# A change to a kernel

A Trainium2 kernel in Tile. Each change is traced through the code before it is run; then its result is given, and at the end why.

## The inputs

From the reference program:

~~~python
D_MODEL = 1024
BATCH = 1
SEQ = 1024
DEPTH = 1
N_ATTN_HEADS = 4
ATTN_HEAD_DIM = 64
ATTN_V_DIM = 2 * ATTN_HEAD_DIM
ATTN_QK_WIDTH = N_ATTN_HEADS * 2 * ATTN_HEAD_DIM
ATTN_WIDTH = N_ATTN_HEADS * ATTN_V_DIM
ROPE_THETA = 10000.0
Q_BLOCK = 128
CONV_WIDTH = 512
CONV_SIZE = 3
PEER_HEADS = 8
PEER_N_KEYS = 128
PEER_N_EXPERTS = PEER_N_KEYS * PEER_N_KEYS
PEER_HALF_DIM = 128
PEER_TOPK = 16
TOKEN_CHUNK = 128
NORM_EPS = 1e-6
IN_SIZES = (ATTN_QK_WIDTH, ATTN_QK_WIDTH, ATTN_WIDTH, CONV_WIDTH, CONV_WIDTH, CONV_WIDTH, D_MODEL, D_MODEL)
IN_WIDTH = 2 * ATTN_QK_WIDTH + ATTN_WIDTH + 3 * CONV_WIDTH + 2 * D_MODEL
kernel_name = "hybrid_diffattn_shortconv_peer_block"
_drawn_inputs = setup_inputs
def setup_inputs(seed: int = 0) -> dict:
    key = jax.random.key(seed)
    ks = jax.random.split(key, 20)
    f32 = jnp.float32
    n = lambda k, shape, sc: jax.random.normal(k, shape, f32) * sc
    return {
        "x": n(ks[0], (BATCH, SEQ, D_MODEL), 1.0),
        "attn_norm_w": 1.0 + n(ks[1], (DEPTH, D_MODEL), 0.01),
        "w_in": n(ks[2], (DEPTH, D_MODEL, IN_WIDTH), D_MODEL ** -0.5),
        "lambda_q1": n(ks[3], (DEPTH, ATTN_HEAD_DIM), 0.1),
        "lambda_k1": n(ks[4], (DEPTH, ATTN_HEAD_DIM), 0.1),
        "lambda_q2": n(ks[5], (DEPTH, ATTN_HEAD_DIM), 0.1),
        "lambda_k2": n(ks[6], (DEPTH, ATTN_HEAD_DIM), 0.1),
        "subln_w": 1.0 + n(ks[7], (DEPTH, ATTN_V_DIM), 0.01),
        "conv_w": n(ks[8], (DEPTH, CONV_SIZE, CONV_WIDTH), CONV_SIZE ** -0.5),
        "w_proj_attn": n(ks[9], (DEPTH, ATTN_WIDTH, D_MODEL), ATTN_WIDTH ** -0.5),
        "w_proj_conv": n(ks[10], (DEPTH, CONV_WIDTH, D_MODEL), CONV_WIDTH ** -0.5),
        "w_out": n(ks[11], (DEPTH, D_MODEL, D_MODEL), D_MODEL ** -0.5),
        "ffn_norm_w": 1.0 + n(ks[12], (DEPTH, D_MODEL), 0.01),
        "w_query": n(ks[13], (DEPTH, D_MODEL, PEER_HEADS * 2 * PEER_HALF_DIM), D_MODEL ** -0.5),
        "sub_keys": n(ks[14], (DEPTH, PEER_HEADS, 2, PEER_N_KEYS, PEER_HALF_DIM), PEER_HALF_DIM ** -0.5),
        "expert_u": n(ks[15], (DEPTH, PEER_N_EXPERTS, D_MODEL), D_MODEL ** -0.5),
        "expert_v": n(ks[16], (DEPTH, PEER_N_EXPERTS, D_MODEL), PEER_HEADS ** -0.5),
        "final_norm_w": 1.0 + n(ks[17], (D_MODEL,), 0.01),
    }
def setup_inputs(seed=0):
    import zlib
    import numpy as np
    out = dict(_drawn_inputs(seed))
    spreads = {}
    factors = {'attn_norm_w': 2.833,
     'lambda_q1': 12.741,
     'lambda_q2': 64.0,
     'subln_w': 40.488,
     'ffn_norm_w': 28.192,
     'final_norm_w': 33.034,
     'lambda_k1': 3.14}
    for name, (base, spread) in spreads.items():
        noise = np.random.default_rng([zlib.crc32(name.encode()), seed]).standard_normal(out[name].shape)
        drawn = base * np.exp(spread * noise) if base else spread * noise
        out[name] = __import__('jax').numpy.asarray(drawn.astype(out[name].dtype))
    for name, factor in factors.items():
        out[name] = (out[name] * factor).astype(out[name].dtype)
    return out
~~~

## The kernel

This version passes the check below. Parts that the changes do not touch are left out, as marked.

~~~python
from contextlib import ExitStack
import numpy as np
import concourse.bass as bass
import concourse.tile as tile
from concourse import mybir
from concourse._compat import with_exitstack
from concourse.masks import make_identity
F32 = mybir.dt.float32
BF16 = mybir.dt.bfloat16
F32R = mybir.dt.float32r
I32 = mybir.dt.int32
U32 = mybir.dt.uint32
AF = mybir.ActivationFunctionType
ALU = mybir.AluOpType
AX = mybir.AxisListType
PSUM = bass.MemoryType.PSUM
P = 128
S = 1024
D = 1024
NT = S // P
KD = D // P
GROUPS = ((0, 2), (2, 4), (6, 2))
DENSE = 1
GB = GROUPS[DENSE][1] * P
NB = GROUPS[DENSE][1]
B0 = GROUPS[DENSE][0]
ATILES = [t for g, (t0, n) in enumerate(GROUPS) if g != DENSE for t in range(t0, t0 + n)]
NH = 4
DH = 64
HM = 2 * NH
CW = 512
CT = CW // P
PH = 8
NK = 128
TOPK = 16
EPS = 1e-6
LAMBDA_INIT = 0.2
NEG = -3.0e38
KB = 2
NE = PH * TOPK
UVT = 5
# ... lines 42 to 50 stand in the diff
POOL_EVERY = (2, 2, 4, 4)
W_HOW = "pava"
TLS = True
ATT = ((8, 2), (6, 2), (4, 1))
@with_exitstack
def block_kernel(ctx, tc, x, wqkv, wcols, wpr, wo, wq, skT, uv, uT, an_w, fn_w, fin_w, sub_w,
                 conv_w, lq1, lk1, lq2, lk2, cosT, sinT, out):
    nc = tc.nc
    V, A, PL, PE, SP = nc.vector, nc.scalar, nc.gpsimd, nc.tensor, nc.sync
    left, right = ExitStack(), ExitStack()
    ctx.callback(left.close)
    ctx.callback(right.close)
    def pool(name, bufs=1, stack=None, **kw):
        return (stack or left).enter_context(tc.tile_pool(name=name, bufs=bufs, **kw))
    def rpool(name, bufs=1, stack=None):
        return (stack or right).enter_context(tc.tile_pool(name=name, bufs=bufs, side="right"))
    def pspool(name, bufs, stack):
        return pool(name, bufs, stack, space=PSUM)
    const = pool("const")
    tiny = pool("tiny", 4)
    idxp = pool("idxp", len(ATILES))
    dram = pool("dram", space=bass.MemoryType.DRAM)
    h_d = dram.tile([S, D], F32, name="h_d")
    hn_d = dram.tile([S, D], F32, name="hn_d")
    sc_d = dram.tile([S, 2 * PH * NK], F32, name="sc_d")
    xT_d = dram.tile([P, KD, S], F32, name="xT_d")
    kT_d = dram.tile([NH, P, 2, S], F32, name="kT_d")
    v_d = dram.tile([NH, P, NT, P], F32, name="v_d")
    hnT_d = dram.tile([P, KD, GB], F32, name="hnT_d")
# ... lines 80 to 84 left out
    iota = const.tile([P, NK], F32, name="iota")
    PL.iota(iota, pattern=[[1, NK]], base=0, channel_multiplier=0, allow_small_or_imprecise_dtypes=True)
    nlam = const.tile([P, 1], F32, name="nlam")
    def rows_bcast(pl, src, n, name):
        t = pl.tile([P, n], F32, name=name)
        SP.dma_start(out=t, in_=bass.AP(tensor=src.tensor, offset=src.offset, ap=[[0, P], [1, n]]))
        return t
    with ExitStack() as st:
# ... lines 93 to 96 left out
        for i in range(2):
            V.scalar_tensor_tensor(ltmp, lv[2 * i], 1.0, lv[2 * i + 1], op0=ALU.mult, op1=ALU.mult,
                                   accum_out=lsum[:, i:i + 1])
# ... lines 100 to 103 left out
    pro = ExitStack()
# ... lines 105 to 107 left out
    SP.dma_start(out=subw, in_=sub_w)
    V.tensor_scalar(subw, subw, 0.5 * (1.0 - LAMBDA_INIT), None, op0=ALU.mult)
    cw_t = pcon.tile([P, CT, 3], F32, name="cw_t")
    SP.dma_start(out=cw_t, in_=conv_w)
    cos_t = pcon.tile([P, NT, DH], F32, name="cos_t")
    SP.dma_start(out=cos_t, in_=cosT.rearrange("(n p) d -> p n d", p=P))
    sin_t = pcon.tile([P, NT, DH], F32, name="sin_t")
    SP.dma_start(out=sin_t, in_=sinT.rearrange("(n p) d -> p n d", p=P))
    halo = pcon.tile([P, len(GROUPS), KD, 2], F32, name="halo")
    zedge = pcon.tile([P, CT, 1], F32, name="zedge")
    ps = {}
    gens = []
    def start(gen, us):
        gens.append([gen, us, us])
        return gens[-1]
    def tick(us):
        for g in list(gens):
            g[1] -= us
            while g in gens and g[1] <= 0:
                g[1] += g[2]
                if next(g[0], "end") == "end":
                    gens.remove(g)
    def drain(g):
        if g in gens:
            gens.remove(g)
            for _ in g[0]:
                pass
# ... lines 135 to 140 left out
    def norm_rows(src, w_b, dst, junk, tag):
        ss = tiny.tile([P, 1], F32, name=f"ss_{tag}", tag=f"ss_{tag}")
        A.activation(junk, src, AF.Square, accum_out=ss)
        r = rstd_of(ss, D, 1, tag)
        V.scalar_tensor_tensor(dst, src, r, w_b, op0=ALU.mult, op1=ALU.mult)
    def four_transposes(dst, srcs):
        pt = ps['g'].tile([P, 4, P], F32, name="pt", tag="g")
        for k, s in enumerate(srcs):
            PE.transpose(out=pt[:, k, :], in_=s, identity=ident)
        A.copy(out=dst, in_=pt)
        tick(0.25)
    def transposes(src, dst, t0):
        for k0 in range(0, KD, 4):
            four_transposes(dst[:, k0:k0 + 4, t0:t0 + P],
                            [src[:, (k0 + k) * P:(k0 + k + 1) * P] for k in range(4)])
    def unit(wp, src, c):
        t = wp.tile([P, 2048], F32, name="w", tag="w")
        SP.dma_start(out=t, in_=src)
        return t.rearrange("p (k c) -> p k c", c=c)
    def units_k(wp, src, n):
        u = [unit(wp, src[n, i], 512) for i in range(2)]
        return [u[k // 4][:, k % 4, :] for k in range(KD)]
    def gemm(pd, lhs, rhs, us=0.853):
        n = len(lhs)
        for i in range(n):
            PE.matmul(pd, lhsT=lhs[i], rhs=rhs[i], start=i == 0, stop=i == n - 1)
        tick(us * n)
    def kts(t, sl):
        return [t[:, k, sl] for k in range(t.shape[1])]
    def row(wk, name):
        return wk.tile([P, D], F32, name=name, tag="row")
    def half(wk, name, n=512):
        return wk.tile([P, n], F32, name=name, tag="half")
    def rope(wk, pq, c, s):
        n = DH // 2
        pv = pq.rearrange("p (h d) -> p h d", d=DH)
        a, b = (half(wk, f"rope_{i}", pq.shape[1]) for i in "ab")
        av, bv = (t.rearrange("p (h d) -> p h d", d=DH) for t in (a, b))
        if len(c.shape) == 4:
            pv, av, bv = (t.rearrange("p (i m) d -> p i m d", m=2) for t in (pv, av, bv))
        V.tensor_tensor(out=av, in0=pv, in1=c, op=ALU.mult)
        V.tensor_tensor(out=bv[..., :n], in0=pv[..., n:], in1=s[..., :n], op=ALU.mult)
        V.tensor_tensor(out=bv[..., n:], in0=pv[..., :n], in1=s[..., n:], op=ALU.mult)
        V.tensor_add(a, a, b)
        return a.rearrange("p (h d) -> p h d", d=DH)
    def hm_transposes(st, dst):
        for h0 in range(0, st.shape[1], 4):
            four_transposes(dst[:, h0:h0 + 4, :],
                            [st[:, h0 + k].rearrange("p a d -> p (a d)") for k in range(4)])
    def stacked(wk, name, n=HM):
        t = wk.tile([P, D], F32R, name=name, tag="row")[:, :n * 2 * DH]
        return t.rearrange("p (h a d) -> p h a d", a=2, d=DH)
    def keys_values(xA):
        with ExitStack() as st:
            ps["g"] = pspool("ps_kv", 8, st)
# ... lines 196 to 294 stand in the diff
            wk = pool("convw", 5, stack=st)
            for ct in range(CT):
                if ct % 2 == 0:
                    wb, wc, wx = (unit(wring, wcols[2 * j + ct // 2], 256) for j in range(3))
                cs = slice((ct % 2) * P, (ct % 2 + 1) * P)
                z = wk.tile([P, n + 2], F32, name="z", tag="z", bufs=2)
                pc = ps['g'].tile([P, n], F32, name="pc", tag="g")
                gemm(pc, kts(wc, cs), allk)
                c = half(wk, "c", n)
                A.copy(out=c, in_=pc)
                px = ps['g'].tile([P, n], F32, name="px", tag="g")
                gemm(px, kts(wx, cs), allk)
                V.tensor_mul(z[:, 1:n + 1], px, c)
                if g == 0:
                    V.memset(z[:, 0:1], 0.0)
                else:
                    V.tensor_copy(out=z[:, 0:1], in_=zedge[:, ct, :])
                if g < len(GROUPS) - 1:
                    ph = ps['g'].tile([P, 4], F32, name="ph", tag="g")
                    for j, w in enumerate((wc, wx)):
                        gemm(ph[:, 2 * j:2 * j + 2], kts(w, cs), kts(halo[:, g], slice(0, 2)), 0.1)
                    hh = tiny.tile([P, 4], F32, name="hh", tag="hh")
                    V.tensor_copy(out=hh, in_=ph)
# ... lines 318 to 321 left out
                y = half(wk, "y", n)
                V.tensor_scalar(y, z[:, 0:n], cw_t[:, ct, 0:1], None, op0=ALU.mult)
                V.scalar_tensor_tensor(y, z[:, 1:n + 1], cw_t[:, ct, 1:2], y, op0=ALU.mult, op1=ALU.add)
                V.scalar_tensor_tensor(y, z[:, 2:n + 2], cw_t[:, ct, 2:3], y, op0=ALU.mult, op1=ALU.add)
                pb = ps['g'].tile([P, n], F32, name="pb", tag="g")
                gemm(pb, kts(wb, cs), allk)
                V.scalar_tensor_tensor(uTc[:, ct, :], pb, 0.5, y, op0=ALU.mult, op1=ALU.mult)
    def merge(n, wring, xT, j, src, mT):
        allk = kts(xT, slice(0, n))
        with ExitStack() as st:
            wk = pool("mrgw", 3, stack=st)
            for dt in range(KD):
                if dt % 4 == 0:
                    wp = unit(wring, wpr[j, dt // 4], 512)
                if dt % 2 == 0:
                    wg = unit(wring, wcols[6 + 4 * j + dt // 2], 256)
                pg = ps['g'].tile([P, n], F32, name="pg", tag="g")
                gemm(pg, kts(wg, slice((dt % 2) * P, (dt % 2 + 1) * P)), allk)
                sg = half(wk, "sg", n)
                A.activation(sg, pg, AF.Tanh, scale=0.5)
                py = ps['g'].tile([P, n], F32, name="py", tag="g")
                gemm(py, kts(wp, slice((dt % 4) * P, (dt % 4 + 1) * P)), kts(src, slice(0, n)))
                dst = mT[:, dt, :] if j == 1 else sg
                V.scalar_tensor_tensor(dst, sg, 1.0, py, op0=ALU.add, op1=ALU.mult)
                if j == 0:
                    PL.tensor_add(mT[:, dt, :], mT[:, dt, :], sg)
    def mix(t0, nt, keep_hn, wring, mT, hnT):
        with ExitStack() as st:
            wk = pool("mixw", 6, stack=st)
            fn_b = rows_bcast(pool("mixn", stack=st), fn_w, D, "fn_b")
            xts = []
            for i in range(nt):
# ... lines 354 to 364 stand in the diff
                        SP.dma_start(out=h_d[tt * P:(tt + 1) * P, :], in_=xt)
                        hn = row(wk, "hn")
# ... lines 367 to 397 stand in the diff
        V.max_index(out=i16[:, 0:8], in_max=v16[:, 0:8], in_values=vals)
        V.match_replace(out=tmp, in_to_replace=v16[:, 0:8], in_values=vals, imm_value=NEG)
        V.max(out=v16[:, 8:16], in_=tmp)
        V.max_index(out=i16[:, 8:16], in_max=v16[:, 8:16], in_values=tmp)
    def select_gen(small, tt, ev, gw):
        hh = PH // 2
        sh = [P, hh, TOPK, TOPK]
        s3 = [P, hh, TOPK]
        t = small
        for a in range(2):
            sc = t([P, PH, NK], F32, "sc")
            SP.dma_start(out=sc, in_=sc_d[tt * P:(tt + 1) * P, a * PH * NK:(a + 1) * PH * NK]
                         .rearrange("p (h c) -> p h c", c=NK))
            sv, si = t([P, PH, TOPK], F32, "sv"), t([P, PH, TOPK], U32, "si")
            for hp in range(PH):
                top16(t, sc[:, hp, :], NK, sv[:, hp, :], si[:, hp, :])
                yield
            sf = t([P, PH, TOPK], F32, "sf")
            V.tensor_copy(out=sf, in_=si)
            svv = sv.rearrange("p (h q) k -> p h q k", q=2)
            sfv = sf.rearrange("p (h q) k -> p h q k", q=2)
            tv, ti = t(s3, F32, "tv"), t(s3, U32, "ti")
            cd = t(sh, F32, "cd")
            V.tensor_tensor(out=cd, in0=svv[:, :, 0, :].unsqueeze(3).broadcast_to(sh),
                            in1=svv[:, :, 1, :].unsqueeze(2).broadcast_to(sh), op=ALU.add)
            yield
            for h in range(hh):
                top16(t, cd[:, h].rearrange("p a b -> p (a b)"), TOPK * TOPK, tv[:, h, :], ti[:, h, :])
                yield
            for j, (op, n) in enumerate(((ALU.logical_shift_right, 4), (ALU.bitwise_and, 15))):
                pi, pf = t(s3, U32, "pi"), t(s3, F32, "pf")
                V.tensor_scalar(pi, ti, n, None, op0=op)
                V.tensor_copy(out=pf, in_=pi)
                oh = t(sh, F32, "cd")
                V.tensor_tensor(out=oh, in0=pf.unsqueeze(3).broadcast_to(sh),
                                in1=iota[:, :TOPK].unsqueeze(1).unsqueeze(1).broadcast_to(sh), op=ALU.is_equal)
                PL.tensor_tensor(out=oh, in0=oh, in1=sfv[:, :, j, :].unsqueeze(2).broadcast_to(sh), op=ALU.mult)
                V.tensor_reduce(out=ev[j][:, a * 64:(a + 1) * 64].rearrange("p (h k) -> p h k", k=TOPK), in_=oh,
                                axis=AX.X, op=ALU.add)
                yield
            dv = t(s3, F32, "dv")
            V.tensor_tensor(out=dv, in0=tv, in1=tv[:, :, 0:1].broadcast_to(s3), op=ALU.subtract)
            A.activation(tv, dv, AF.Exp)
            zz = t([P, hh], F32, "zz")
            V.tensor_reduce(out=zz, in_=tv, axis=AX.X, op=ALU.add)
            V.reciprocal(out=zz, in_=zz)
            V.tensor_tensor(out=gw[:, a * 64:(a + 1) * 64].rearrange("p (h k) -> p h k", k=TOPK), in0=tv,
                            in1=zz.unsqueeze(2).broadcast_to(s3), op=ALU.mult)
            yield
    def experts_of(small):
        return [small([P, NE], F32, f"e{j}") for j in range(2)]
    def arena(gat):
        free = [gat.tile([P, 2 * D], F32, name="uvt", tag="uvt", bufs=UVT) for _ in range(2)]
        used, made = [0, 0], {}
        def t(shape, dt, name):
            if name not in made:
                n = int(np.prod(shape[1:]))
                b = next(b for b in range(2) if used[b] + n <= 2 * D)
                made[name] = free[b][:, used[b]:used[b] + n]
                used[b] += n
            v = made[name].bitcast(dt)
            names = "abcd"[:len(shape) - 1]
            if len(names) == 1:
                return v
            return v.rearrange(f"p ({' '.join(names)}) -> p {' '.join(names)}",
                               **{x: k for x, k in zip(names, shape[1:])})
        return t
    def select_a(gat, tiles):
        for tt in tiles:
            idx = idxp.tile([P, NE], I32, name="idx", tag="idx")
            gw = idxp.tile([P, NE], F32, name="gw", tag="gw")
            t = arena(gat)
            ev = experts_of(t)
# ... lines 471 to 485 stand in the diff
            for b in range(P // WT):
                buf = wf.tile([P, NK, WT], F32, name="wbuf", tag="wbuf", bufs=1)
                for q in range(0, WT, WQ):
# ... lines 489 to 496 stand in the diff
                        if how == "a":
                            A.activation(o1[:, t, :], iota, AF.Abs, bias=n1[:, tk])
                            A.activation(o1[:, t, :], o1[:, t, :], AF.Relu, scale=nw[:, tk], bias=w[:, tk])
# ... lines 500 to 513 stand in the diff
                yield
            tt, idx, gw = sels[c]
            hn = gat.tile([P, D], F32, name="hng", tag="hng")
            SP.dma_start(out=hn, in_=hn_d[tt * P:(tt + 1) * P, :])
            acc = gat.tile([P, D], F32, name="acc", tag="acc")
            SP.dma_start(out=acc, in_=h_d[tt * P:(tt + 1) * P, :])
# ... lines 520 to 567 stand in the diff
            merge(n, wring, xT, 1, uTc, mT)
# ... lines 569 to 598 stand in the diff
    hp = pool("hp")
    hacc = hp.tile([P, NB, D], F32, name="hacc")
    SP.dma_start(out=hacc, in_=h_d[B0 * P:B0 * P + GB, :].rearrange("(i p) d -> p i d", p=P))
    hh = hp.tile([P, KD, GB], F32R, name="hnh")
    hl = hp.tile([P, KD, GB], F32R, name="hnl")
    with ExitStack() as st:
        hr = pool("hr", 4, stack=st)
        for k in range(0, KD, 2):
            t = hr.tile([P, 2, GB], F32, name="hraw", tag="hraw")
            SP.dma_start(out=t, in_=hnT_d[:, k:k + 2, :])
# ... lines 609 to 615 stand in the diff
        A.copy(out=hi, in_=t)
        lo = dn.tile(shape, F32R, name=f"{tag}l", tag=f"{tag}l", bufs=bufs)
        eng.tensor_sub(lo, t, hi.bitcast(F32))
        return hi, lo
    def passes(ps, lhs, rhs, first, last):
        n = len(lhs)
        for k in range(n):
            for j, (a, b) in enumerate(((0, 0), (0, 1), (1, 0))):
                PE.matmul(ps, lhsT=lhs[k][a], rhs=rhs[k][b],
                          start=first and k == 0 and j == 0, stop=last and k == n - 1 and j == 2)
        tick(0.213 * 3 * n)
    wts = {}
    def expert_in(i):
        b = i // BLK
        if i % BLK == 0:
            wts[b] = dn.tile([P, GB // WT, BLK, WT], F32, name="wt", tag="wt", bufs=1)
            SP.dma_start(out=wts[b], in_=w_d[:, :, i:i + BLK, :].rearrange("c p i t -> p c i t"))
        ur = dn.tile([P, D], F32, name="ur", tag="ur", bufs=2)
        SP.dma_start(out=ur, in_=uT[i])
        u = split(ur, "uh", 2, [P, D], PL)
        z = ps_z.tile([P, GB], F32, name="z", tag="z")
        passes(z, [(u[0][:, k * P:(k + 1) * P], u[1][:, k * P:(k + 1) * P]) for k in range(KD)],
               [(hh[:, k, :], hl[:, k, :]) for k in range(KD)], True, True)
        p = dn.tile([P, GB], F32, name="pr", tag="pr", bufs=1)
        A.activation(p, z, AF.Gelu)
        V.tensor_mul(p.rearrange("p (c t) -> p c t", t=WT), p.rearrange("p (c t) -> p c t", t=WT),
                     wts[b][:, :, i % BLK, :])
        return split(p, "ph", 5, [P, GB], V)
    def expert_v(i):
        vr = dn.tile([P, D], F32, name="vr", tag="vr", bufs=2)
        SP.dma_start(out=vr, in_=uv[i * P:(i + 1) * P, D:])
        return split(vr, "vh", 4, [P, D], V)
    def expert_out(pv, vv):
        for t in range(NB):
            for hf in range(2):
                ds = slice(hf * 512, (hf + 1) * 512)
                ps = ps_v.tile([P, 512], F32, name="pout", tag="v")
# ... lines 653 to 655 left out
    pv, vv = [], []
    for i in range(NK):
        pv.append(expert_in(i))
        if i % BLK == 0 and i:
            expert_out(pv[:BLK], vv)
            pv, vv = pv[BLK:], []
        vv.append(expert_v(i))
    expert_out(pv, vv)
    drain(gather)
# ... lines 665 to 667 left out
        SP.dma_start(out=out[(B0 + t) * P:(B0 + t + 1) * P, :], in_=y)
# ... lines 669 to 678 left out
def kernel(**inputs):
# ... lines 680 to 708 left out
    args = [nc.dram_tensor(k, v.shape, mybir.dt.from_np(v.dtype), kind="ExternalInput").ap() for k, v in arrays.items()]
    args.append(nc.dram_tensor("out_0", (S, D), F32, kind="ExternalOutput").ap())
# ... lines 711 to 714 left out
~~~

## The check

Each version is built for the chip and then run in the instruction-level simulator with its race detector on. The run must end, and the outputs must be finite and agree with the reference within bounds. A version can fail by a data race, a semaphore race, a deadlock, NaN or inf, wrong values, a read of memory that it has not written, or a refusal by the build. The simulator fills memory that was never written with NaN and refuses most reads of bytes that still belong to an earlier tile. Tile gives a tile its slot at its first write; tiles of one tag take their slots in the order in which the code first writes them, while other ready work may be reordered; a deadlock over slots is found when the kernel is built.

## Change 1, to the kernel above

~~~diff
--- before.py
+++ after.py
@@ -42,9 +42,9 @@
 BLK = 4
 WT = 32
 WQ = 8
-GATHER_B = 5.9
-GATHER_A = 8.0
-GATHER_DENSE = 10.4
+GATHER_PRO = (0, 3.0, 6.0)
+GATHER_ATT = 10.0
+GATHER_DENSE = 5.2
 SEL_STEP = 1.5
 W_STEP = 2.6
 LATER = 0
@@ -196,99 +196,156 @@
             wk = pool("kvw", 10, stack=st)
             wp = pool("kvwt", 4, stack=st)
             an_b = rows_bcast(pool("kvn", stack=st), an_w, D, "an_b")
-            wkk = units_k(wp, wqkv, 1)
-            wv = units_k(wp, wqkv, 2)
-            for tt in range(NT):
+            def x_norm(tt):
+                xt = wk.tile([P, D], F32, name="xt", tag="xt", bufs=3)
+                SP.dma_start(out=xt, in_=x[tt * P:(tt + 1) * P, :])
+                xn = row(wk, "xn")
+                norm_rows(xt, an_b, xn, xn, "x")
+                return xn
+            def x_transposes(tt, xn):
                 if tt < GROUPS[0][1]:
                     dst, t0 = xA, tt * P
                 else:
                     dst, t0 = row(wk, "xTs").rearrange("p (k t) -> p k t", t=P), 0
-                xt = row(wk, "xt")
-                SP.dma_start(out=xt, in_=x[tt * P:(tt + 1) * P, :])
-                xn = row(wk, "xn")
-                norm_rows(xt, an_b, xn, xn, "x")
                 transposes(xn, dst, t0)
                 if tt >= GROUPS[0][1]:
-                    SP.dma_start(out=xT_d[:, :, tt * P:(tt + 1) * P], in_=dst)
+                    PL.dma_start(out=xT_d[:, :, tt * P:(tt + 1) * P], in_=dst)
                 for g, (g0, _) in enumerate(GROUPS[1:]):
                     if tt == g0:
                         V.tensor_copy(out=halo[:, g], in_=dst[:, :, 0:2])
-                lhs = kts(dst, slice(t0, t0 + P))
-                pk = ps['g'].tile([P, HM * DH], F32, name="pk", tag="g")
+                return kts(dst, slice(t0, t0 + P))
+            xn = x_norm(0)
+            wkk = units_k(wp, wqkv, 1)
+            wv = units_k(wp, wqkv, 2)
+            lhs = x_transposes(0, xn)
+            for tt in range(NT):
+                pk = ps["g"].tile([P, HM * DH], F32, name="pk", tag="g")
                 gemm(pk, lhs, wkk)
+                if tt < NT - 1:
+                    xn = x_norm(tt + 1)
+                pv = ps["g"].tile([P, NH * P], F32, name="pv", tag="g")
+                gemm(pv, lhs, wv)
                 bc = [t[:, tt, :].unsqueeze(1).broadcast_to([P, HM, DH]) for t in (cos_t, sin_t)]
                 kr = rope(wk, pk, *bc)
                 kst = stacked(wk, "kst")
                 A.copy(out=kst[:, :, 0, :], in_=kr)
                 V.tensor_sub(kst[:, :, 1, :], kr, kst[:, :, 0, :].bitcast(F32))
+                if tt < NT - 1:
+                    lhs = x_transposes(tt + 1, xn)
                 kt = row(wk, "kt").rearrange("p (h t) -> p h t", t=P)
                 hm_transposes(kst.bitcast(F32), kt)
-                pv = ps['g'].tile([P, NH * P], F32, name="pv", tag="g")
-                gemm(pv, lhs, wv)
                 vt = half(wk, "vt").rearrange("p (h e) -> p h e", e=P)
                 A.copy(out=vt, in_=pv.rearrange("p (h e) -> p h e", e=P))
                 for h in range(NH):
-                    SP.dma_start(out=kT_d[h, :, :, tt * P:(tt + 1) * P], in_=kt[:, 2 * h:2 * h + 2, :])
-                SP.dma_start(out=v_d.rearrange("h p n e -> p h n e")[:, :, tt, :], in_=vt)
+                    PL.dma_start(out=kT_d[h, :, :, tt * P:(tt + 1) * P], in_=kt[:, 2 * h:2 * h + 2, :])
+                PL.dma_start(out=v_d.rearrange("h p n e -> p h n e")[:, :, tt, :], in_=vt)
     def attention(t0, nt, wring, xT, aT, rows, kvb):
         n = nt * P
         with ExitStack() as st:
             wk = pool("attw", rows, stack=st)
-            qp = pool("attq", 1, stack=st)
+            hk = pool("atth", 4, stack=st)
+            qp = pool("attq", 2, stack=st)
             kvp = pool("attkv", kvb, stack=st)
             w = units_k(wring, wqkv, 0)
             bc = [t[:, t0:t0 + nt, :].unsqueeze(2).broadcast_to([P, nt, 2, DH]) for t in (cos_t, sin_t)]
-            for h in range(NH):
+            def load_kv(h):
                 kT = kvp.tile([P, 2, S], F32R, name="kT", tag="kT")
                 PL.dma_start(out=kT, in_=kT_d[h])
                 vk = kvp.tile([P, NT, P], F32, name="vk", tag="vk")
                 SP.dma_start(out=vk, in_=v_d[h])
-                pq = ps['g'].tile([P, n], F32, name="pq", tag="g")
+                return kT, vk
+            def queries(h):
+                pq = ps["g"].tile([P, n], F32, name="pq", tag="g")
                 for i in range(nt):
                     gemm(pq[:, i * P:(i + 1) * P], kts(xT, slice(i * P, (i + 1) * P)),
                          [u[:, h * P:(h + 1) * P] for u in w], 0.213)
-                qr = rope(wk, pq, *bc)
+                    if i < nt - 1:
+                        yield
+                qr = rope(hk, pq, *bc)
                 qh, ql = stacked(wk, "qh", 2 * nt), stacked(wk, "ql", 2 * nt)
                 A.activation(qh, qr.unsqueeze(2).broadcast_to([P, 2 * nt, 2, DH]), AF.Copy, scale=DH ** -0.5)
                 for d in range(2):
                     V.scalar_tensor_tensor(ql[:, :, d, :], qr, DH ** -0.5, qh[:, :, d, :].bitcast(F32),
                                            op0=ALU.mult, op1=ALU.subtract)
+                yield
                 qT = qp.tile([P, 2, 2 * nt, P], F32R, name="qT", tag="qT")
                 for j, s in enumerate((qh, ql)):
                     hm_transposes(s.bitcast(F32), qT[:, j])
-                at = half(wk, "at", n).rearrange("p (i e) -> p i e", e=P)
-                ss = tiny.tile([P, nt], F32, name="ss_a", tag="ss_a")
-                for i in range(nt):
-                    pm, rz = [], tiny.tile([P, 2], F32, name="rz", tag="rz")
-                    zs = tiny.tile([P, 2], F32, name="zs", tag="zs")
-                    for m in range(2):
-                        pss = ps['s'].tile([P, S], F32, name="ps", tag="s")
-                        for hf in range(2):
-                            for j in range(2):
-                                PE.matmul(pss[:, hf * 512:(hf + 1) * 512], lhsT=qT[:, j, 2 * i + m, :],
-                                          rhs=kT[:, m, hf * 512:(hf + 1) * 512], start=j == 0, stop=j == 1)
-                        tick(0.853)
-                        nm = tiny.tile([P, 1], F32, name="nm", tag="nm")
-                        V.tensor_reduce(out=nm, in_=pss, axis=AX.X, op=ALU.max, negate=True)
-                        p = row(wk, f"p{m}")
-                        A.activation(p, pss, AF.Exp, bias=nm, accum_out=zs[:, m:m + 1])
-                        pm.append(p)
-                    V.reciprocal(out=rz, in_=zs)
-                    V.scalar_tensor_tensor(rz[:, 1:2], rz[:, 1:2], nlam, zs[:, 0:1], op0=ALU.mult, op1=ALU.mult)
-                    V.scalar_tensor_tensor(pm[0], pm[1], rz[:, 1:2], pm[0], op0=ALU.mult, op1=ALU.add)
-                    dT = row(wk, "dT").rearrange("p (k t) -> p k t", t=P)
-                    transposes(pm[0], dT, 0)
-                    po = ps['g'].tile([P, P], F32, name="po", tag="g")
-                    gemm(po, kts(dT, slice(0, P)), kts(vk, slice(0, P)), 0.213)
-                    A.activation(at[:, i, :], po, AF.Copy, scale=rz[:, 0:1])
-                    jk = tiny.tile([P, P], F32, name="jk", tag="jk", bufs=1)
-                    A.activation(jk, at[:, i, :], AF.Square, accum_out=ss[:, i:i + 1])
+                qs[h] = qT
+            def scores_of(h, i):
+                pss = []
+                for m in range(2):
+                    pt = ps["s"].tile([P, S], F32, name="ps", tag="s")
+                    for hf in range(2):
+                        for j in range(2):
+                            PE.matmul(pt[:, hf * 512:(hf + 1) * 512], lhsT=qs[h][:, j, 2 * i + m, :],
+                                      rhs=kvs[h][0][:, m, hf * 512:(hf + 1) * 512], start=j == 0, stop=j == 1)
+                    tick(0.853)
+                    pss.append(pt)
+                return pss
+            def exps(pss):
+                zs = tiny.tile([P, 2], F32, name="zs", tag="zs")
+                pm = []
+                for m in range(2):
+                    nm = tiny.tile([P, 1], F32, name="nm", tag="nm")
+                    V.tensor_reduce(out=nm, in_=pss[m], axis=AX.X, op=ALU.max, negate=True)
+                    p = row(wk, f"p{m}")
+                    A.activation(p, pss[m], AF.Exp, bias=nm, accum_out=zs[:, m:m + 1])
+                    pm.append(p)
+                return pm, zs
+            def difference(pm, zs):
+                rz = tiny.tile([P, 2], F32, name="rz", tag="rz")
+                V.reciprocal(out=rz, in_=zs)
+                V.scalar_tensor_tensor(rz[:, 1:2], rz[:, 1:2], nlam, zs[:, 0:1], op0=ALU.mult, op1=ALU.mult)
+                V.scalar_tensor_tensor(pm[0], pm[1], rz[:, 1:2], pm[0], op0=ALU.mult, op1=ALU.add)
+                return rz
+            def head_out(h):
+                at, ss = ats[h]
                 r = rstd_of(ss, P, nt, "a")
                 V.tensor_mul(at, at, r.unsqueeze(2).broadcast_to([P, nt, P]))
-                pt = ps['g'].tile([P, n], F32, name="pt", tag="g")
+                yield
+                pt = ps["g"].tile([P, n], F32, name="pt", tag="g")
                 for i in range(nt):
                     PE.transpose(out=pt[:, i * P:(i + 1) * P], in_=at[:, i, :], identity=ident)
                 A.activation(aT[:, h, :], pt, AF.Copy, scale=subw)
+            qs, kvs, ats, side = {}, {0: load_kv(0)}, {}, []
+            def side_step():
+                while side:
+                    if next(side[0], "end") != "end":
+                        return
+                    side.pop(0)
+            for _ in queries(0):
+                pass
+            seq = [(h, i) for h in range(NH) for i in range(nt)]
+            pm, zs = exps(scores_of(0, 0))
+            for k, (h, i) in enumerate(seq):
+                if i == 0:
+                    at = half(hk, "at", n).rearrange("p (i e) -> p i e", e=P)
+                    ats[h] = at, tiny.tile([P, nt], F32, name="ss_a", tag="ss_a")
+                    if h + 1 < NH:
+                        kvs[h + 1] = load_kv(h + 1)
+                        side.append(queries(h + 1))
+                at, ss = ats[h]
+                p0 = pm[0]
+                rz = difference(pm, zs)
+                if nt == 2 or i == nt - 1:
+                    while h + 1 < NH and h + 1 not in qs and i == nt - 1:
+                        side_step()
+                pss = scores_of(*seq[k + 1]) if k + 1 < len(seq) else None
+                dT = row(wk, "dT").rearrange("p (k t) -> p k t", t=P)
+                transposes(p0, dT, 0)
+                if pss:
+                    pm, zs = exps(pss)
+                side_step()
+                po = ps["g"].tile([P, P], F32, name="po", tag="g")
+                gemm(po, kts(dT, slice(0, P)), kts(kvs[h][1], slice(0, P)), 0.213)
+                A.activation(at[:, i, :], po, AF.Copy, scale=rz[:, 0:1])
+                jk = tiny.tile([P, P], F32, name="jk", tag="jk", bufs=1)
+                A.activation(jk, at[:, i, :], AF.Square, accum_out=ss[:, i:i + 1])
+                if i == nt - 1:
+                    side.append(head_out(h))
+            while side:
+                side_step()
     def conv(g, n, wring, xT, uTc):
         allk = kts(xT, slice(0, n))
         with ExitStack() as st:
@@ -354,11 +411,12 @@
                 tt = t0 + i
                 xts.append(row(wk, "xt2"))
                 SP.dma_start(out=xts[i], in_=x[tt * P:(tt + 1) * P, :])
+            later = []
             for j in range(2):
                 w = units_k(wring, wo, j)
                 for i in range(nt):
                     tt, xt = t0 + i, xts[i]
-                    ph = ps['g'].tile([P, 512], F32, name="ph2", tag="g")
+                    ph = ps["g"].tile([P, 512], F32, name="ph2", tag="g")
                     gemm(ph, kts(mT, slice(i * P, (i + 1) * P)), w)
                     V.tensor_add(xt[:, j * 512:(j + 1) * 512], ph, xt[:, j * 512:(j + 1) * 512])
                     if j == 1:
@@ -367,31 +425,39 @@
                         norm_rows(xt, fn_b, hn, hn, "h")
                         if keep_hn:
                             SP.dma_start(out=hn_d[tt * P:(tt + 1) * P, :], in_=hn)
-                        transposes(hn, hnT, i * P)
-    def scores(t0, nt, wring, hnT):
+                        if later:
+                            transposes(*later.pop(0))
+                        later.append((hn, hnT, i * P))
+            transposes(*later.pop(0))
+    def scores(t0, nt, wring, hnT, sk, done):
         with ExitStack() as st:
             wk = pool("scow", 4, stack=st)
-            sk = pool("scok", stack=st).tile([P, 2 * PH, NK], F32, name="sk")
-            SP.dma_start(out=sk, in_=skT)
             n = 2 * P
+            def finish(q, dst, hp):
+                pc = ps["g"].tile([P, 2, NK], F32, name="pcs", tag="g")
+                for i in range(2):
+                    PE.matmul(pc[:, i, :], lhsT=q[:, i * P:(i + 1) * P], rhs=sk[:, hp, :], start=True, stop=True)
+                tick(0.427)
+                s = half(wk, "scs", n).rearrange("p (i c) -> p i c", c=NK)
+                A.copy(out=s, in_=pc)
+                A.dma_start(out=dst[:, :, hp * NK:(hp + 1) * NK], in_=s)
             for i0 in range(0, nt, 2):
+                later = []
                 r0 = (t0 + i0) * P
                 dst = sc_d[r0:r0 + n, :].rearrange("(i p) c -> p i c", p=P)
                 for hp in range(2 * PH):
                     if hp % 2 == 0:
                         w = unit(wring, wq[hp // 2], 256)
-                    pq = ps['g'].tile([P, n], F32, name="pq2", tag="g")
+                    pq = ps["g"].tile([P, n], F32, name="pq2", tag="g")
                     gemm(pq, kts(w, slice((hp % 2) * P, (hp % 2 + 1) * P)),
                          kts(hnT, slice(i0 * P, i0 * P + n)), 0.427)
                     q = half(wk, "qp", n)
                     A.copy(out=q, in_=pq)
-                    pc = ps['g'].tile([P, 2, NK], F32, name="pcs", tag="g")
-                    for i in range(2):
-                        PE.matmul(pc[:, i, :], lhsT=q[:, i * P:(i + 1) * P], rhs=sk[:, hp, :], start=True, stop=True)
-                    tick(0.427)
-                    s = half(wk, "scs", n).rearrange("p (i c) -> p i c", c=NK)
-                    A.copy(out=s, in_=pc)
-                    SP.dma_start(out=dst[:, :, hp * NK:(hp + 1) * NK], in_=s)
+                    if later:
+                        finish(*later.pop(0))
+                    later.append((q, dst, hp))
+                finish(*later.pop(0))
+                done(i0)
     def top16(small, vals, n, v16, i16):
         tmp = small([P, n], F32, f"tk{n}")
         V.max(out=v16[:, 0:8], in_=vals)
@@ -471,15 +537,28 @@
             yield from select_gen(t, tt, ev, gw)
             V.scalar_tensor_tensor(idx, ev[0], float(NK), ev[1], op0=ALU.mult, op1=ALU.add)
             sels.append((tt, idx, gw))
-    def weights_gen(small, wf):
+    chosen, sels = [], []
+    state = {"sel": []}
+    def select_b(t, tiles):
+        for tt in tiles:
+            ev = [state["wfe"].tile([P, NE], F32, name=f"e{j}", tag=f"e{j}", bufs=2) for j in range(3)]
+            yield from select_gen(t, tt, ev[:2], ev[2])
+            chosen.append(ev)
+    def weights_gen(wf):
+        later = []
+        def finish(buf, q, o1, o2):
+            for t in range(0, WQ, 4):
+                pw = ps["w"].tile([P, 4, NK], F32, name="pw", tag="w")
+                for u in range(4):
+                    PE.matmul(pw[:, u, :], lhsT=o2[:, t + u, :], rhs=o1[:, t + u, :], start=True, stop=True)
+                A.copy(out=buf[:, :, q + t:q + t + 4], in_=pw.rearrange("p t i -> p i t"))
         for c in range(NB):
-            ev = experts_of(small)
-            gw = small([P, NE], F32, "gwB")
-            yield from select_gen(small, B0 + c, ev, gw)
-            pt = ps['w'].tile([P, 4, P], F32, name="ptw", tag="w")
-            for j, s in enumerate((*ev, gw)):
+            while c >= len(chosen):
+                yield
+            pt = ps["w"].tile([P, 4, P], F32, name="ptw", tag="w")
+            for j, s in enumerate(chosen[c]):
                 PE.transpose(out=pt[:, j, :], in_=s, identity=ident)
-            tr = wf.tile([P, 5, P], F32, name="tr", tag="tr", bufs=1)
+            tr = wf.tile([P, 5, P], F32, name="tr", tag="tr", bufs=2)
             A.copy(out=tr[:, 0:3, :], in_=pt[:, 0:3, :])
             A.activation(tr[:, 3:5, :], pt[:, 0:3:2, :], AF.Copy, scale=-1.0)
             i1, i2, w, n1, nw = (tr[:, j, :] for j in range(5))
@@ -489,8 +568,6 @@
                     t0 = b * WT + q
                     o1 = wf.tile([P, WQ, NK], F32, name="o1", tag="o1")
                     o2 = wf.tile([P, WQ, NK], F32, name="o2", tag="o2")
-                    V.tensor_tensor(out=o2, in0=i2[:, t0:t0 + WQ].unsqueeze(2).broadcast_to([P, WQ, NK]),
-                                    in1=iota.unsqueeze(1).broadcast_to([P, WQ, NK]), op=ALU.is_equal)
                     for t in range(WQ):
                         tk = slice(t0 + t, t0 + t + 1)
                         how = W_HOW[t % len(W_HOW)]
@@ -500,14 +577,14 @@
                         else:
                             e = V if how == "v" else PL
                             e.tensor_scalar(o1[:, t, :], iota, i1[:, tk], w[:, tk], op0=ALU.is_equal, op1=ALU.mult)
-                    for t in range(0, WQ, 4):
-                        pw = ps['w'].tile([P, 4, NK], F32, name="pw", tag="w")
-                        for u in range(4):
-                            PE.matmul(pw[:, u, :], lhsT=o2[:, t + u, :], rhs=o1[:, t + u, :], start=True, stop=True)
-                        A.copy(out=buf[:, :, q + t:q + t + 4], in_=pw.rearrange("p t i -> p i t"))
+                    V.tensor_tensor(out=o2, in0=i2[:, t0:t0 + WQ].unsqueeze(2).broadcast_to([P, WQ, NK]),
+                                    in1=iota.unsqueeze(1).broadcast_to([P, WQ, NK]), op=ALU.is_equal)
+                    if later:
+                        finish(*later.pop(0))
+                    later.append((buf, q, o1, o2))
                     yield
+                finish(*later.pop(0))
                 SP.dma_start(out=w_d[c * (P // WT) + b], in_=buf)
-    sels = []
     def gather_gen(gat):
         for c in range(len(ATILES)):
             while c >= len(sels):
@@ -520,48 +597,66 @@
             junk = gat.tile([P, D], BF16, name="junk", tag="junk")
             acc2 = gat.tile([P, D], F32, name="acc2", tag="acc2")
             PL.memset(acc2, 0.0)
-            for kb in range(0, NE, KB):
-                zt = tiny.tile([P, KB], F32, name="zt", tag="zt")
+            steps = NE // KB
+            pend = None
+            for n in range(steps + 1):
                 tiles = []
-                for k in range(KB):
+                for k in range(KB if n < steps else 0):
                     t = gat.tile([P, 2 * D], F32, name="uvt", tag="uvt", bufs=UVT)
                     PL.indirect_dma_start(out=t[:], out_offset=None, in_=uv,
-                                          in_offset=bass.IndirectOffsetOnAxis(ap=idx[:, kb + k:kb + k + 1], axis=0))
+                                          in_offset=bass.IndirectOffsetOnAxis(
+                                              ap=idx[:, n * KB + k:n * KB + k + 1], axis=0))
                     tiles.append(t)
-                with tc.high_priority(offset=-LATER):
+                if pend:
+                    kb = (n - 1) * KB
+                    zt = tiny.tile([P, KB], F32, name="zt", tag="zt")
                     for k in range(KB):
-                        V.scalar_tensor_tensor(junk, tiles[k][:, 0:D], 1.0, hn, op0=ALU.mult, op1=ALU.mult,
+                        V.scalar_tensor_tensor(junk, pend[k][:, 0:D], 1.0, hn, op0=ALU.mult, op1=ALU.mult,
                                                accum_out=zt[:, k:k + 1])
                     wt = tiny.tile([P, KB], F32, name="wt", tag="wt")
                     A.activation(wt, zt, AF.Gelu)
+                    yield
                     V.tensor_mul(wt, wt, gw[:, kb:kb + KB])
                     for k in range(KB):
-                        vv = tiles[k][:, D:2 * D]
+                        vv = pend[k][:, D:2 * D]
                         if (kb + k) % POOL_EVERY[c] == 0:
                             A.activation(vv, vv, AF.Copy, scale=wt[:, k:k + 1])
                             PL.tensor_add(acc2, acc2, vv)
                         else:
                             V.scalar_tensor_tensor(acc, vv, wt[:, k:k + 1], acc, op0=ALU.mult, op1=ALU.add)
-                yield
+                    yield
+                pend = tiles
             V.tensor_add(acc, acc, acc2)
             norm_rows(acc, fin_b, acc, junk, "o")
             SP.dma_start(out=out[tt * P:(tt + 1) * P, :], in_=acc)
-    gather = sel = None
-    selst = ExitStack()
+    gather = sel = wgt = None
+    selst, wfs = ExitStack(), ExitStack()
     ctx.push(selst)
+    ctx.push(wfs)
+    xbs = pro.enter_context(ExitStack())
+    xTB = pool("xTB", stack=xbs).tile([P, KD, GB], F32, name="xTB")
+    def pace(us):
+        if gather:
+            gather[1] = min(gather[1], us)
+            gather[2] = us
     for g, (t0, nt) in enumerate(GROUPS):
         n = nt * P
         with ExitStack() as st:
             wring = pool(f"wring{g}", 3, stack=st)
             grp = pool(f"grp{g}", stack=st)
-            xT = grp.tile([P, KD, n], F32, name="xT", tag="actT")
+            if g == DENSE:
+                xT = hnT = xTB
+            else:
+                xT = grp.tile([P, KD, n], F32, name="xT", tag="actT")
             if g == 0:
                 keys_values(xT)
+                SP.dma_start(out=xTB, in_=xT_d[:, :, B0 * P:B0 * P + GB])
+            elif g != DENSE:
+                SP.dma_start(out=xT, in_=xT_d[:, :, t0 * P:t0 * P + n])
             ps["g"], ps["s"] = pspool(f"ps_g{g}", 4 if g < 2 else 2, st), pspool(f"ps_s{g}", 2, st)
             if g == 2:
                 ps["w"] = pspool("ps_w", 2, st)
-            if g:
-                SP.dma_start(out=xT, in_=xT_d[:, :, t0 * P:t0 * P + n])
+                wgt = start(weights_gen(rpool("wf", 2, stack=wfs)), W_STEP)
             uTc = grp.tile([P, CT, n], F32, name="uTc", tag="au")
             conv(g, n, wring, xT, uTc)
             mT = grp.tile([P, KD, n], F32, name="mT", tag="mT")
@@ -569,30 +664,42 @@
             if g == 1:
                 drain(sel)
             aT = grp.tile([P, NH, n], F32, name="aT", tag="au")
+            pace(GATHER_ATT)
             attention(t0, nt, wring, xT, aT, *ATT[g])
+            pace(GATHER_PRO[g])
             merge(n, wring, xT, 0, aT, mT)
-            hnT = grp.tile([P, KD, n], F32, name="hnT", tag="actT")
+            if g != DENSE:
+                hnT = grp.tile([P, KD, n], F32, name="hnT", tag="actT")
+            sk = pool("scok", stack=st).tile([P, 2 * PH, NK], F32, name="sk")
+            SP.dma_start(out=sk, in_=skT)
             mix(t0, nt, g != DENSE, wring, mT, hnT)
-            scores(t0, nt, wring, hnT)
+            def done(i0):
+                if g == 1:
+                    if i0 == 0:
+                        selp = rpool("selB", stack=selst)
+                        def small(shape, dt, name):
+                            return selp.tile(shape, dt, name=name, tag=name)
+                        state["small"] = small
+                        state["wfe"] = rpool("wfe", stack=selst)
+                    state["sel"].append(start(select_b(state["small"], range(t0 + i0, t0 + i0 + 2)), SEL_STEP))
+            scores(t0, nt, wring, hnT, sk, done)
             if g == 2:
-                drain(sel)
+                for x_ in state["sel"]:
+                    drain(x_)
+                drain(wgt)
                 wfs.close()
                 selst.close()
             if g == DENSE:
                 SP.dma_start(out=hnT_d, in_=hnT)
+        if g == DENSE:
+            xbs.close()
         if g == 0:
             gat = rpool("gat")
             fin_b = rows_bcast(gat, fin_w, D, "fin_b")
             sel = start(select_a(gat, range(t0, t0 + nt)), SEL_STEP)
-            gather = start(gather_gen(gat), GATHER_B)
+            gather = start(gather_gen(gat), GATHER_PRO[1])
         elif g == 1:
-            selp = rpool("selB", stack=selst)
-            def small(shape, dt, name):
-                return selp.tile(shape, dt, name=name, tag=name)
-            wfs = ExitStack()
-            ctx.push(wfs)
-            sel = start(weights_gen(small, rpool("wf", 2, stack=wfs)), W_STEP)
-            gather[2] = GATHER_A
+            pace(GATHER_PRO[2])
     pro.close()
     ps_z = pspool("ps_z", 2, left)
     ps_v = pspool("ps_v", 4, left)
@@ -609,7 +716,7 @@
             A.copy(out=hh[:, k:k + 2, :], in_=t)
             V.tensor_sub(hl[:, k:k + 2, :], t, hh[:, k:k + 2, :].bitcast(F32))
     sel = start(select_a(gat, range(GROUPS[2][0], NT)), SEL_STEP)
-    gather[2] = GATHER_DENSE
+    pace(GATHER_DENSE)
     dn = pool("dn")
     def split(t, tag, bufs, shape, eng):
         hi = dn.tile(shape, F32R, name=tag, tag=tag, bufs=bufs)
~~~

### Trace

**1. The hunks, in order.**
- Constants: `GATHER_B`/`GATHER_A` become `GATHER_PRO`/`GATHER_ATT`; these are pacing numbers only.
- `keys_values`: the norm of the next tile moves ahead; `xt` gets its own tag with 3 bufs; stores move to the `PL` queue.
- `attention`: becomes a pipeline with `side` generators, a new pool `atth`, and `attq` with 2 bufs.
- `mix`/`scores`: transposes and the second matmul are deferred by one trip; `sk` is passed in; `done(i0)` is called.
- `select_b`: new, with tags `e0`..`e2` at 2 bufs; `weights_gen` reads `chosen`, `tr` gets 2 bufs, `finish` is deferred.
- `gather_gen`: consumption trails the fetch by one step (`pend`), tag `uvt`, 5 bufs.
- Driver: `xTB` shared as `xT = hnT` in group 1; `weights_gen` starts in group 2; two `select_b` generators start in group 1.

**2. keys_values.** `x_norm(0)`, then `x_transposes(0, xn)` gives `lhs`. On trip tt, both gemms read `lhs` before `lhs = x_transposes(tt + 1, xn)` rebinds it. On trip 7 both guards `tt < NT - 1` are false, so nothing is fetched past tile 7. Rows live across a trip are xTs, xn, rope outputs and vt in tag `half`, kst and kt: fewer than 10. The stores from `PL` are plain copies without a cast, and the readers of `xT_d`, `kT_d`, `v_d` are ordered through Tile's tracked DRAM tiles. Closed.

**3. attention, slots in tag `row`.** The tightest case is group 2, `ATT[2] = (4, 1)`, rows 4, nt 2. Does the pipeline need a fifth row? At i=1 the code order is p0, p1 (live), then `difference`, the last reader of p1; then `queries` makes qh and ql; then dT; then the next p0, p1. p0, p1, qh, ql fill four; dT takes p1's slot, whose last read is already coded. The next p0 and p1 take slots of qh and of ql (both read by `hm_transposes` inside the drained `while`). Every release is coded earlier than the write that needs it. Not a fault.

With `kvb` 1 in group 2, `load_kv(h + 1)` is coded at i=0 of head h, while `kvs[h]` is still read later by `scores_of(h, 1)` and the `vk` gemm. Those later reads must be scheduled ahead of the waiting load. They do not depend on the new kT, because `scores_of(h+1, 0)` comes after them in data and code. The load simply waits; the reads stay ready. No cycle in that tag.

**4. PSUM.** In groups 0 and 1: 4 banks of `g` plus 2 tiles of `[P, 1024]` fp32, 4 banks, total 8. In group 2: 2 + 4 + 2 = 8. `scores_of` takes two `s` tiles after the `exps` of the previous pair was coded. Holds.

**5. mix and scores.** Each `later` list is popped once per trip and once at the end; in `mix`, nt entries are pushed at j=1, nt-1 popped in the loop and one after. `finish` uses q from the previous trip with its own `hp`. `half` has 4 slots: two q and one `scs` live. Sound.

**6. gather.** With an arena holding two of five `uvt` slots, T0, T1, T2 fit and T3 waits for T0. T0's readers (the `scalar_tensor_tensor`, the `Copy` and the `PL.tensor_add`) are coded after T3's DMA but do not depend on T3, and ready work may go round it. At n = steps, `tiles` is empty and `pend` is consumed, so the last pair is read. No cycle here.

**7. Two `select_b` generators.** Group 1 has nt = 4, so `done(0)` starts generator X (tiles 2, 3) and `done(2)` starts generator Y (tiles 4, 5). Both receive `state["small"]`, which is `selp.tile(shape, dt, name=name, tag=name)` from `rpool("selB", stack=selst)`, whose default is `bufs=1`. One slot per name is therefore shared by X and Y. Do they overlap?

Yields per half `a`: 8 + 1 + 4 + 2 + 1 = 16; per tile 32; per generator 64. Between `done(0)` and `done(2)` come 16 gemms of 0.427·8 = 3.416 and 16 `finish` ticks of 0.427, in all 61.488. At `SEL_STEP = 1.5` that is 40 calls of X (41 would need 61.5). X still has 24 yields to make when Y starts, and nothing drains X there: the drain is `for x_ in state["sel"]: drain(x_)`, only after group 2's scores. So they overlap.

**8. The interleaving by hand.** The first tick after `done(2)` is the `pc` gemm of group 2's `conv`, 8·0.853 = 6.824.
- X makes calls 41 to 45: cd, then four `top16` of width 256.
- Y makes calls 1 to 4: takes `sc` (call it scY), sv, si, and four `top16` with `tk128`. X's previous `sc` was last read at call 40, and its sv and si at 41, so these waits close.

The second tick is the `px` gemm, at 13.648 in total.
- X makes calls 46 to 50. Call 49 begins a=1 of X's second tile: `sc = t([P, PH, NK], F32, "sc")` (scX), then `top16` with `tmp = small([P, n], F32, f"tk{n}")` (tmpX).
- Y then makes calls 5 to 9: further `top16` calls with tmpY5, tmpY6 and so on, reading scY.

**9. Is there a cycle in those slots?** scX needs the only `sc` slot, held by scY until Y's call 8 has read it. Y's call 5 contains `V.match_replace(out=tmp, ... in_values=vals ...)` into tmpY5, and then `V.max(out=v16[:, 8:16], in_=tmp)`. tmpY5 belongs to tag `tk128`, with one slot, and is first written in code after tmpX of call 49. Tiles of one tag are first written in code order, so tmpY5 cannot go before tmpX. tmpX is written by a `match_replace` whose `in_values` is scX. Thus scX waits for scY's release, which waits for Y's calls 5 to 8, which wait for tmpY5, which waits for tmpX, which waits for scX. The ring is closed. The same ring runs through `sv`: X's new sv waits for Y's sv, which Y's call 9 reads.

**10. Can reordering escape it?** Moving other ready work does not help: each edge is either data or the single slot of a tag. A small shift in the ticks would change only which call of X meets Y; X has the whole of a=1 left when Y is partly through its first eight.

**11. Remaining places.** `weights_gen` waits in code on `len(chosen)`; `e0`..`e2` have 2 bufs and `o1`, `o2` have 2, matching the one-step delay of `finish`. `xTB` used as both xT and hnT is written in `mix` after `merge` has read it, a tracked order. The whole SBUF total cannot be formed from the printed lines.

**12. Weighing.** The slot ring in `selB` is independent of timing and is expected when Tile allocates slots at build. Nothing else traced comes before it. The forecast is a deadlock found by the build.

Verdict before the run: it deadlocks (chance of passing: 6 in 100).

### Result

The version deadlocked.

~~~text
DeadlockException: Deadlock detected!
Tile sc_6837 (needed by I-6838, InstDMACopy from kernel.py::475) is waiting for a slot of tag 'sc' (without tag= or offset=, a tile's tag is its name) of pool 'selB' (bufs=1); all of that tag's slots are held by sc_6712.
If the tiles on a line above must be live at the same time, raise bufs= for their tag or give some of them another tag.
  line 818, in kernel: with tile.TileContext(nc, schedule_with_timeline_sim=TLS) as tc:
~~~

## Trying a fix

Step 9 already closed this ring: sc_6837 is likely its scX and sc_6712 its scY, in pool 'selB' with bufs=1. The two generators must take turns. A wait in `select_b`, counted on `chosen`, supplies that without enlarging the pool.

~~~diff
--- before.py
+++ after.py
@@ -542,4 +542,6 @@
     def select_b(t, tiles):
         for tt in tiles:
+            while len(chosen) < tt - B0:
+                yield
             ev = [state["wfe"].tile([P, NE], F32, name=f"e{j}", tag=f"e{j}", bufs=2) for j in range(3)]
             yield from select_gen(t, tt, ev[:2], ev[2])
~~~

Tile 4 now starts only when `chosen` holds tiles 2 and 3, so X's `selB` uses all precede Y's. The drains run X before Y, so the wait ends. Space is unchanged. Tile 4's `e0` may wait for transposes coded later in `weights_gen`, but those do not depend on it. A second fault hidden in the attention pipeline or the gather is the main remaining risk. Chance of passing: 77 in 100.

The patched version passed the check.

The patched version passed, which confirms that taking turns breaks the ring; it was not run on a chip. The patch cures the fault and gives up only X and Y's interleaving. "The two generators must take turns" is too strong: the message also offers more `bufs=` or other tags. The forecast's transposes "coded later" are not: at `W_STEP = 2.6`, `weights_gen` codes tile 2's in the first tick after `done(2)`.

## Why change 1 failed

The rule comes from the check's text: tiles of one tag are first written in the order of the code, so two one-slot tags, as `sc` and `tk128` here, shared by two interleaved generators can make each wait for the other.

In the kernel before change 1, a single `weights_gen` held the one-slot `small` and ran `select_gen` tile after tile, so one tile's uses were all coded before the next tile's first write.

On a chip. The build stops while the instructions are being ordered, so no program exists and nothing reaches a chip.

The trace in hindsight. Steps 7 to 9 decided it, and their counts hold: 16 yields per half, 32 per tile, 64 per generator; 54.656 + 6.832 = 61.488, hence 40 calls; then X makes 41 to 45 and 46 to 50 while Y makes 1 to 4 and 5 to 9. The `tk128` link is traced, not named by the message.

Step 3 gives a false reason for `kvb` 1: on the last block of head h, `scores_of(h + 1, 0)` is coded before that block's `vk` gemm, not after it, and that gemm does not feed it. The `vk` gemm reads no `kT`, so the finding of no cycle there does not rest on that order. Step 8 also counts Y's call 9 among the `top16` calls; it is the call that makes `cd`. Step 10 claims too much: the edge from tmpX to tmpY5 is the code order of first writes, which the ticks set. This ring needs X's call 49 to be coded before Y's call 8, so a shift that codes Y's call 8 first would break it; whether another ring would then close was not traced.

The patched version leaves the attention and `uvt` lines of steps 3 and 6 as they were and passed. The SBUF total that step 11 left open was accepted by the build as well, since the patch adds no tile.

To carry over. When a change lets two or more generators, or instances of one, take tiles of the same tags with few slots, count their yields against the pacing. If two of them can interleave, follow each tag's first writes in code order for a ring.
